# A change to a kernel

A Trainium2 kernel in raw Bass. Each change is traced through the code before it is run; then its result is given, and at the end why.

## The inputs

From the reference program:

~~~python
D_MODEL = 1024
BATCH = 1
SEQ = 512
DEPTH = 1
CHUNK = 64
Q_BLOCK = 128
HEAD_DIM = 64
H_DIFF = 4
H_FOX = 6
H_CHUNK = 6
N_PREV_CHUNKS = 8
REL_CLIP = 128
D_FF = 2816
CONV_WIDTH = 3
PLE_DIM = 256
EPS = 1e-6
NEG_INF = -1e30
W_DIFF = H_DIFF * HEAD_DIM
W_FOX = H_FOX * HEAD_DIM
W_CHUNK = H_CHUNK * HEAD_DIM
MIX_WIDTH = W_DIFF + W_FOX + W_CHUNK
IN_SIZES = (W_DIFF,) * 5 + (W_FOX,) * 3 + (H_FOX,) + (W_CHUNK,) * 3
IN_COLS = sum(IN_SIZES)
IN_SPLITS = tuple(int(c) for c in np.cumsum(IN_SIZES)[:-1])
ALIBI_SLOPES = tuple(2.0 ** (-8.0 * (h + 1) / H_DIFF) for h in range(H_DIFF))
SSD_EXPAND = 2
D_SSD = SSD_EXPAND * D_MODEL
SSD_HEADDIM = 64
SSD_HEADS = D_SSD // SSD_HEADDIM
SSD_GROUPS = 8
SSD_STATE = 128
SSD_CONV = 4
SSD_CHUNK = 128
D_XBC = D_SSD + 2 * SSD_GROUPS * SSD_STATE
POOL_WINDOWS = (2, 4, 8, 16)
POOL_GROUPS = len(POOL_WINDOWS)
D_POOL = D_MODEL
POOL_GDIM = D_POOL // POOL_GROUPS
N_BRANCHES = 2
N_EXPERTS = 64
TOP_K = 8
N_EXPERT_GROUPS = 8
def setup_inputs(seed=0):
    out = dict(first_inputs(seed))
    for name, value in second_inputs(seed + 1).items():
        if name != "x":
            out[name + "_2"] = value
    return out
def setup_inputs(seed=0):
    import zlib
    import numpy as np
    out = dict(_drawn_inputs(seed))
    spreads = {}
    factors = {'rel_bias': 3.892,
     'ln_ple': 3.96,
     'norm_mix_g_2': 6.093,
     'conv_b_2': 48.312,
     'D_skip_2': 64.0,
     'ssd_norm_g_2': 51.416,
     'pool_scale_2': 20.559,
     'final_norm_g_2': 7.783,
     'conv_b': 3.03,
     'norm_ffn_g_2': 8.0,
     'router_bias_2': 8.0}
    for name, (base, spread) in spreads.items():
        noise = np.random.default_rng([zlib.crc32(name.encode()), seed]).standard_normal(out[name].shape)
        drawn = base * np.exp(spread * noise) if base else spread * noise
        out[name] = __import__('jax').numpy.asarray(drawn.astype(out[name].dtype))
    for name, factor in factors.items():
        out[name] = (out[name] * factor).astype(out[name].dtype)
    return out
~~~

## The kernel

This version passes the check below. Parts that the changes do not touch are left out, as marked.

~~~python
import math
from contextlib import ExitStack
import concourse.bass as bass
from concourse import mybir
P = 128
T = 512
D = 1024
KD = D // P
TT = T // P
HD = 64
N_DIFF, N_FOX, N_CHUNK = 4, 6, 6
HEADS = N_DIFF + N_FOX + N_CHUNK
FF = 2816
FT = FF // P
# ... lines 15 to 23 left out
FE = 256
# ... lines 25 to 38 left out
def places(sizes):
    at, found = 0, {}
# ... lines 41 to 46 left out
NSLOT = 3
PANEL = KD * 512
RING = NSLOT * PANEL
ARENA = 25648
# ... lines 51 to 56 left out
def two_blocks(nc, A, out_T, u_rows, y_rows):
# ... lines 58 to 63 left out
    with ctx:
# ... lines 65 to 67 left out
        def S(name):
            if name not in sems:
                sems[name] = ctx.enter_context(nc.semaphore(name))
            return sems[name]
# ... lines 72 to 85 left out
        arena = sb("arena", [P, RING + ARENA])
        banks = [ctx.enter_context(nc.psum_tensor(f"bank{i}", [P, 512], f32)) for i in range(8)]
        NORM = 7
        def lay(first, **shapes):
            made = {}
            for name, shape in shapes.items():
                n = 1
                for s in shape:
                    n *= s
                assert first + n <= RING + ARENA, (name, first + n - RING - ARENA)
                v = arena[:, first:first + n]
                if len(shape) == 2:
                    v = v.rearrange("p (a b) -> p a b", b=shape[1])
                if len(shape) == 3:
                    v = v.rearrange("p (a b c) -> p a b c", b=shape[1], c=shape[2])
                made[name] = v
                first += n
            made["end"] = first
            return made
# ... lines 105 to 123 left out
        SUMS = {name: 3 * n - 2 for n, name in enumerate(("n1", "n2", "n3", "n4", "n5", "n6"))}
        att = lay(RING, qk=(20, T), V=(TT, D))
        TABLES = RING + 20 * T + TT * D
# ... lines 127 to 129 left out
        att.update(lay(F8_AT, F8=(T,)))
        att.update(lay(Z_HIGH_AT, tab_chunk=(N_CHUNK, T)))
        att.update(lay(PT2_AT, pt2=(TT, T)))
        att.update(lay(PANEL + KD * N_CHUNK * HD, tab_diff=(2, T)))
        assert PANEL + KD * N_CHUNK * HD + 2 * T <= 2 * PANEL
        fgt = lay(PT2_AT + 2 * T, x=(T,), l=(T,))
        T_AT = [KD * N_CHUNK * HD, KD * N_CHUNK * HD + T, F8_AT - 2 * T, F8_AT - T,
                2 * PANEL + KD * (N_FOX * HD + N_FOX), PT2_AT + TT * T]
        assert T_AT[1] + T <= PANEL and T_AT[4] + T <= 3 * PANEL and T_AT[5] + T <= RING + ARENA
        def t_tile(m):
            return arena[:, T_AT[m % 6]:T_AT[m % 6] + T]
# ... lines 141 to 145 left out
        ffn = lay(RING, hid=(FT, T), cv=(6, T), sg=(2, T), ada=(2, T))
        split_at = arena_at + 4 * ffn["end"]
        def rounded(name, shape, at):
            return nc.alloc_sbuf_tensor_at(name, shape, f32r, offset=at)
        z_x_high = rounded("z_x_high", [P, KD, T], arena_at + 4 * TABLES)
        z_w_high = [rounded("z_w_high0", [P, KD * (N_FOX * HD + N_FOX)], arena_at + 4 * Z_HIGH_AT),
                    rounded("z_w_high1", [P, KD * 2 * P], arena_at + 4 * PT2_AT),
                    rounded("z_w_high2", [P, KD * N_CHUNK * HD], arena_at + 4 * PANEL)]
        x_high = rounded("x_high", [P, KD, T], split_at)
        w_high = rounded("w_high", [P, 2, 2 * KD * P], split_at + 4 * KD * T)
        x_low = rounded("x_low", [P, KD, T], hn_at)
        w_low = rounded("w_low", [P, NSLOT, PANEL], arena_at)
        w_low_flat = rounded("w_low_flat", [P, NSLOT * PANEL], arena_at)
        in2_high = rounded("in2_high", [P, 2, PANEL // 2], arena_at + 4 * 2 * PANEL)
        hid_low = rounded("hid_low", [P, FT, T], arena_at + 4 * RING)
# ... lines 161 to 167 stand in the diff
                   a=(T,), acs=(T,))
        cum_parts = rounded("cum_parts", [P, T], arena_at + 4 * mix["end"])
        cum_high = rounded("cum_high", [P, T], arena_at + 4 * (dtk["end"] + 6 * (PAD + T) + 2 * PAD))
        CUM_PICK = rounded("cum_pick", [P, SH], small_at + 4 * 120)
        ssd = lay(dtk["end"], zs=(4, T), xs=(4, T), B=(2, T), C=(2, T), xtok=(2, 3 * P),
                  xdt=(2, 2 * P), xdec=(2, 2 * P), CB=(2, P), Ex=(2, HPG * P), L=(2, HPG * P),
                  CE=(2, HPG * P), state=(HPG * HD,), carry=(HPG * HD,))
        ssd["th"] = sq[:, 2:4, :]
        late = lay(dtk["end"], gs=(16, T), tmp=(2, T), y_sq=(4, T))
        Y_SQ, Y_INV = late["y_sq"], sq[:, 2:4, :]
        late["end"] = dtk["end"] + 18 * T
        in2_x = [rounded(f"in2_x{k}", [P, T], at) for k, at in enumerate(
            [shp_at + 4 * SHAPES[name][0] for name in ("dist", "causal", "chunked")] +
            [sq_at, sq_at + 4 * T, arena_at + 4 * ssd["end"], inv_at + 4 * T, inv_at])]
        wo_x_high = rounded("wo_x_high", [P, KD, T], arena_at + 4 * RING)
        wo_w_high = [rounded("wo_w_high0", [P, KD, 2 * P], arena_at + 4 * TABLES),
                     rounded("wo_w_high1", [P, KD, 2 * P], arena_at + 4 * (RING + 20 * T))]
        ple_x_high = rounded("ple_x_high", [P, KD, T], arena_at + 4 * ple["end"])
        yn_low = rounded("yn_low", [P, 16, T], arena_at + 4 * RING)
        yn_high = [rounded("yn_high0", [P, 2, T], arena_at + 4 * (dtk["end"] + 16 * T)), rounded("yn_high1", [P, KD, T], hn_at)]
        br_high = rounded("br_high", [P, 4, D], arena_at + 4 * 2 * PANEL)
        pooled_low = rounded("pooled_low", [P, KD, T], arena_at + 4 * (RING + 16 * T))
        pooled_high = [rounded("pooled_high0", [P, 4, T], sq_at), rounded("pooled_high1", [P, 2, T], inv_at),
                       rounded("pooled_high2", [P, 2, T], arena_at + 4 * (late["end"] + 2 * KD * P))]
        mixed_high = rounded("mixed_high", [P, KD, T], arena_at + 4 * (RING + 2 * KD * P))
        ple_w_high = [rounded(f"ple_w_high{i}", [P, KD, 2 * P], at)
                      for i, at in enumerate((split_at + 4 * (FT - 8) * T, arena_at + 4 * (ple["end"] + 12 * T)))]
        late_w_high = [rounded("late_w_high0", [P, KD, 2 * P], arena_at + 4 * late["end"]),
                       rounded("late_w_high1", [P, KD, 2 * P], arena_at + 4 * RING)]
        y_rows = nc.dram_tensor("y_halves", (2 * Y_ROWS, D), f32, kind="Internal").ap()
        moe = lay(0, gu=(4, 2 * KD * FE), dn=(4, 2 * D))
        moe.update(lay(4 * KD * FE, ut=(TT, D), choice=(TT, TOP, E), prod=(TT, TOP, E)))
        assert moe["end"] == 8 * KD * FE
        moe.update(lay(8 * KD * FE + 4 * D, OHb=(2, TOP, 2 * MAX_BLOCKS), OHs=(2, TOP, P)))
        assert moe["end"] == 8 * KD * FE + 8 * D
        moe.update(lay(moe["end"], sgu=(KD, 512), sdn=(2, D)))
        assert moe["end"] <= late["end"]
        moe.update(lay(moe["end"], ssg=(2, FE), sup=(2, FE), shid=(2, FE), shT=(2, 2 * P), sc=(TT, E), ch=(TT, E), mk=(TT, E),
# ... lines 206 to 215 left out
        moe["zero"] = moe["dn"][:, 0, 0:D]
        inv_flat = inv.rearrange("p a n -> p (a n)")
        PLAN_COLS, _ = places([(name, 1) for name in ("lane", "pos", "free", "pairs", "minus", "half", "back", "expert", "last",
                                                      "new", "first", "needed", "key", "fourth", "fourths", "runs")] +
                              [("bstart", E), ("junk", E), ("order", P), ("in1", TT * TOP), ("in2", TT * TOP),
                               ("in3", TT * TOP), ("at", TT * TOP)])
        def pcol(name):
            at, width = PLAN_COLS[name]
            return inv_flat[:, at:at + width]
# ... lines 225 to 230 left out
        acc = [lay(n * TT * D, acc=(TT, D))["acc"] for n in range(2)]
        moe.update(lay(late["end"] + 2 * KD * P, g2=(D,)))
# ... lines 233 to 246 left out
        PRODUCTS, _ = places([("z", N_QK + 3 * TT + 1), ("wo", KD), ("up", 2 * FT), ("down", 12), ("ple", 2 * KD),
                              ("x", 9), ("pool", KD), ("ssd", 6 * SG), ("gates", 16), ("ssd_out", 15 + KD),
                              ("pool_out", KD), ("wo2", KD), ("router", 1)])
        PRODUCTS = {name: first for name, (first, _) in PRODUCTS.items()}
        ACT_MADE = {name: n + 1 for n, name in enumerate(("lam_exp", "fg_ln", "c_act", "expA", "dt_ln", "dtp_done",
                                                          "tok_done", "g2_row", "scores", "sc_done"))}
        PE_MADE = {name: n + 1 for n, name in enumerate(("tok_ready", "g2_spread", "sc_ready", "counted", "runs_counted",
                                                         "plan_in_rows"))}
        PREPARED = {"halved": 0, "lam_dot": 1, "subln": 3, "neg_lam": 4, "tables": 5}
        PANELS = []
        SLOT_OF, BEFORE, latest = [], [], [-1] * NSLOT
        HALF = PANEL // 2
        SLOT_AT = [s * PANEL for s in range(NSLOT)] + [s * HALF for s in range(4)]
        def slot(i, w):
            v = arena[:, SLOT_AT[SLOT_OF[i]]:SLOT_AT[SLOT_OF[i]] + KD * w]
            return v.rearrange("p (k n) -> p k n", n=w)
        def rows(W, k0, k1, c0, c1):
            return W[k0 * P:k1 * P, c0:c1].rearrange("(k p) n -> p k n", p=P)
        def add_panel(copies, semaphore, value, chosen=None, after=None):
            i = len(PANELS)
            s = latest.index(min(latest)) if chosen is None else chosen
            SLOT_OF.append(s)
            BEFORE.append([latest[s]] if after is None else after)
            if s < NSLOT:
                latest[s] = i
            PANELS.append(([(slot(i, w)[:, 0:b - a, d0:d0 + c1 - c0], rows(W, a, b, c0, c1))
                            for W, a, b, c0, c1, w, d0 in copies], semaphore, value))
            return i
        def one(W, k0, k1, c0, c1):
            return [(W, k0, k1, c0, c1, c1 - c0, 0)]
        Z_PANELS = [(0, 256), (256, 512), (512, 768), (768, 1024), (1024, 1280), (1280, 1536), (1536, 1792),
# ... lines 278 to 281 left out
        for pn, (c0, c1) in enumerate(Z_PANELS):
            if pn in V_PANELS:
                if pn == FORGET_PANEL:
                    Z_GROUPS.append(("fg", pn, V_PANELS[pn][1], N_FOX))
# ... lines 286 to 288 left out
            add_panel(one(A["w_in"], 0, KD, c0, c1), S("product"), PRODUCTS["z"] + len(Z_GROUPS))
        FORGET = [kind for kind, *_ in Z_GROUPS].index("fg")
# ... lines 291 to 296 left out
        for kind, *_ in Z_GROUPS:
            if kind == "qk":
                n_qk += 1
                Z_FREED.append((S("qk_done"), n_qk))
            else:
                n_v += 1
                Z_FREED.append((S("v_done"), n_v))
        wo_panel = len(PANELS)
        for half in range(2):
            add_panel(one(A["w_out"], 0, KD, 512 * half, 512 * half + 512), S("product"), PRODUCTS["wo"] + 4 * half + 4,
                      1 + half, [len(Z_PANELS) - 1])
        up_panels, ada_panels, down_panels = [], [], []
        mlp_slots = sorted(range(NSLOT), key=lambda s: latest[s])
        ada_slot = mlp_slots.pop()
        def add_ada_panel():
            m = len(ada_panels)
            ada_panels.append(add_panel(one(A["w_ada"], 0, KD, 512 * m, 512 * m + 512), S("ada_sum"), KD * (m + 1), ada_slot))
        for q in range(FT // 2):
            up_panels.append(add_panel([(A["w_up"], 0, KD, 256 * q, 256 * q + 256, 512, 0),
                                        (A["w_up"], 0, KD, FF + 256 * q, FF + 256 * q + 256, 512, 256)],
# ... lines 317 to 323 stand in the diff
                                             S("product"), PRODUCTS["down"] + 2 * len(down_panels) + 2))
# ... lines 325 to 330 stand in the diff
        w_in2 = A["w_in_2"]
        IN2 = []
        def add_half_panel(copies, value):
            n = len(IN2)
            IN2.append(add_panel(copies, S("product"), value, NSLOT + n % 4, [latest[n // 2]] if n < 4 else [IN2[n - 4]]))
        for c0, c1, v in ((6144, 6304, 2), (6304, 6560, 4), (6560, 6816, 6), (6816, 6944, 7), (6944, 7200, 9)):
            add_half_panel(one(w_in2, 0, KD, c0, c1), PRODUCTS["x"] + v)
        pool_panel = len(PANELS)
        add_half_panel(one(A["pool_w"], 0, KD, 0, 256), PRODUCTS["pool"] + KD)
# ... lines 340 to 348 left out
        IN2_TILES = [(u, i) for u, unit in enumerate(IN2_UNITS) for i in range(len(unit[2]))]
# ... lines 350 to 352 left out
        SSD_TILE, GATE_TILE = 9, 9 + 6 * SG
        last = {s: [i for i in IN2 if SLOT_OF[i] == NSLOT + s][-1] for s in range(4)}
        FREED = {0: [last[0], last[1]], 1: [last[2], last[3]]}
        br_panel = len(PANELS)
        for n in range(4):
            add_panel(one(A["w_br_ssd"], 4 * n, 4 * n + 4, 0, D), S("product"),
                      PRODUCTS["ssd_out"] + (4 * n + 4 if n < 3 else 15 + KD), 1 - n % 2, FREED[1 - n] if n < 2 else None)
        bp_panel = len(PANELS)
        for half in range(2):
            add_panel(one(A["w_br_pool"], 0, KD, 512 * half, 512 * half + 512), S("product"),
                      PRODUCTS["pool_out"] + 4 * half + 4, 1 - half)
        wo2_panel = len(PANELS)
        for half in range(2):
            add_panel(one(A["w_out_2"], 0, KD, 512 * half, 512 * half + 512), S("product"), PRODUCTS["wo2"] + 4 * half + 4,
                      2 - half, [br_panel + 3] if half == 0 else None)
        router_panel = add_panel(one(A["w_router"], 0, KD, 0, E), S("product"), PRODUCTS["router"] + 1, 0)
        ARRIVED, counted = [], [0] * len(SLOT_AT)
        for i, (copies, _, _) in enumerate(PANELS):
            counted[SLOT_OF[i]] += 16 * len(copies)
            ARRIVED.append(counted[SLOT_OF[i]])
        W_UNITS, _ = places([("z", len(Z_PANELS)), ("wo", 4), ("up", FT), ("down", 12), ("ple", 4), ("in2", len(IN2_UNITS)),
                             ("br", 16), ("pool_out", 4), ("wo2", 4)])
        W_UNITS = {name: first for name, (first, _) in W_UNITS.items()}
        W_LOW, _ = places([("z", len(Z_PANELS)), ("wo", 4), ("up", FT), ("down", 12), ("ple", 4), ("in2", len(IN2_TILES)),
                           ("br", 16), ("pool_out", 4), ("wo2", 4)])
        W_LOW = {name: first for name, (first, _) in W_LOW.items()}
        def in2_part(u, of):
            n, width, _ = IN2_UNITS[u]
            if of == "whole":
                return slot(IN2[n], width)
            at = SLOT_AT[SLOT_OF[IN2[n]]]
            v = in2_high[:, u % 2, :] if of == "high" else w_low_flat[:, at:at + HALF]
            return v[:, 0:KD * width].rearrange("p (k n) -> p k n", n=width)
        def in2_tile(j, of):
            u, i = IN2_TILES[j]
            c, width = IN2_UNITS[u][2][i]
            return in2_part(u, of)[:, :, c:c + width]
        def up_columns(pair, parts):
            return parts.rearrange("p k (t c) -> p k t c", t=2)[:, :, :, P * (pair % 2):P * (pair % 2) + P]
        def z_weights(pn, of):
            n = Z_PANELS[pn][1] - Z_PANELS[pn][0]
            v = {"whole": arena[:, SLOT_OF[pn] * PANEL:(SLOT_OF[pn] + 1) * PANEL], "high": z_w_high[2 if pn == len(Z_PANELS) - 1 else (pn + 1) % 2],
                 "low": w_low[:, SLOT_OF[pn], :]}[of]
            return v[:, 0:KD * n].rearrange("p (k n) -> p k n", n=n)
        def up_high(pair):
            return w_high[:, pair % 2, :].rearrange("p (k t c) -> p k t c", t=2, c=P)
        def up_low(pair):
            return up_columns(pair, w_low[:, SLOT_OF[up_panels[pair // 2]], :].rearrange("p (k n) -> p k n", n=512))
        DOWN_UNITS = [(down_panels[3 * half + n], k0, k1, 4 * half + 2 * pair)
                      for half in range(2) for n, (k0, k1) in enumerate(DOWN_K) for pair in range(2)]
        def unit_weights(j, of):
            pn, k0, k1, t = DOWN_UNITS[j]
            if of == "high":
                return down_high[:, j % 2, :].rearrange("p (k n) -> p k n", n=2 * P)[:, 0:k1 - k0, :]
            panel = slot(pn, 512) if of == "whole" else w_low[:, SLOT_OF[pn], :].rearrange("p (k n) -> p k n", n=512)
            return panel[:, 0:k1 - k0, P * (t % 4):P * (t % 4) + 2 * P]
# ... lines 409 to 424 left out
        def hidden_high(k):
            return hid_high[k // 8 > 0][:, k if k < 8 else k - 8, :]
        def panel_here(eng, i):
            eng.wait_ge(S(f"panel_in_slot{SLOT_OF[i]}"), ARRIVED[i])
# ... lines 429 to 456 left out
        def table(hh, qt):
            if hh < N_DIFF:
                whole = att["tab_diff"][:, hh % 2, :]
            elif hh < N_DIFF + N_FOX:
                whole = const("causal")
            else:
                whole = att["tab_chunk"][:, hh - N_DIFF - N_FOX, :]
# ... lines 464 to 466 left out
        def _(sp):
            for i, (copies, _, _) in enumerate(PANELS):
# ... lines 469 to 471 left out
                for j in BEFORE[i]:
                    if j >= 0:
                        sp.wait_ge(PANELS[j][1], PANELS[j][2])
# ... lines 475 to 478 left out
                for dst, src in copies:
                    sp.dma_start(dst, src).then_inc(S(f"panel_in_slot{SLOT_OF[i]}"), 16)
            sp.wait_ge(S("mixed"), 3 * KD)
            sp.dma_start(moe["sgu"][:, :, 0:FE], A["ws_gate"].rearrange("(k p) n -> p k n", p=P)).then_inc(S("shared_in"), 16)
            sp.dma_start(moe["sgu"][:, :, FE:2 * FE], A["ws_up"].rearrange("(k p) n -> p k n", p=P)).then_inc(S("shared_in"), 16)
            sp.dma_start(moe["sdn"], A["ws_down"].rearrange("(k p) n -> p k n", p=P)).then_inc(S("shared_in"), 16)
# ... lines 485 to 488 left out
            def load(m, of, name, through, k, dst):
# ... lines 490 to 494 left out
                sp.dma_start(dst[:, bass.ds(lane, 1), :].rearrange("p a f -> p (a f)"),
                             A[name][bass.ds(e, 1)].rearrange("a (p k) n -> p (a k n)", k=k)).then_inc(S(f"{name}_in"), 16)
# ... lines 497 to 510 left out
            for m in range(2):
                of = run(m)
                load_up(m, of)
                load_down(m, of)
# ... lines 515 to 519 left out
            with sp.Fori(4, runs) as m:
                of = run(m)
                load_up(m, of)
                load_down(m, of)
# ... lines 524 to 529 left out
            for tt in range(TT):
                for half, (done, value) in enumerate((("norm_out", KD * NORM_OUT["n6"]), ("half_out", 0))):
# ... lines 532 to 536 left out
        def _(pool_eng):
            pool_eng.dma_start(cols[:, :], A["cols"]).then_inc(S("cols_in"), 16)
            first_tables, behind = SHAPES["dist"][0], SHAPES["inv_count"][0]
            for c0, c1 in ((0, first_tables), (behind, N_SHAPES)):
                pool_eng.dma_start(shp[:, c0:c1], A["shape_consts"][:, c0:c1]).then_inc(S("shp_in"), 16)
# ... lines 542 to 544 left out
            pool_eng.dma_start(shp[:, first_tables:behind], A["shape_consts"][:, first_tables:behind])\
                    .then_inc(S("shp_in"), 16)
            for pn in range(len(Z_PANELS)):
                pool_eng.wait_ge(S("w_high"), pn + 1)
                if pn == 0:
                    for k in range(0, KD, 2):
                        pool_eng.tensor_tensor(z_weights(0, "low")[:, k:k + 2, :], z_weights(0, "whole")[:, k:k + 2, :],
                                               z_weights(0, "high")[:, k:k + 2, :].bitcast(f32), ALU.subtract)\
                                .then_inc(S("w_low" if k == KD - 2 else "first_low"), 1)
                    continue
                pool_eng.tensor_tensor(z_weights(pn, "low"), z_weights(pn, "whole"), z_weights(pn, "high").bitcast(f32),
                                       ALU.subtract).then_inc(S("w_low"), 1)
            pool_eng.wait_ge(S("product"), PRODUCTS["z"] + len(Z_GROUPS))
            for f in range(N_CHUNK):
                pool_eng.dma_start(att["tab_chunk"][:, f, :], A["rel_rows"][f]).then_inc(S("rel_in"), 16)
            def low_weights(name, *units):
                for u in units or range(4):
                    pool_eng.wait_ge(S("w_high"), W_UNITS[name] + u + 1)
                    if name == "wo" and u == 0:
                        for k in range(KD):
                            pool_eng.wait_ge(S("probs_done"), 28 + 8 * (k // 2) + k % 2)
                            ins = pool_eng.tensor_tensor(square_weights(name, 0, "low")[:, k, :],
                                                         square_weights(name, 0, "whole")[:, k, :],
                                                         square_weights(name, 0, "high")[:, k, :].bitcast(f32), ALU.subtract)
                        ins.then_inc(S("w_low"), 1)
                        continue
                    pool_eng.tensor_tensor(square_weights(name, u, "low"), square_weights(name, u, "whole"),
                                           square_weights(name, u, "high").bitcast(f32), ALU.subtract)\
                            .then_inc(S("w_low"), 1)
            low_weights("wo")
            for pair in range(FT):
                w = up_columns(pair, slot(up_panels[pair // 2], 512))
                pool_eng.wait_ge(S("w_high"), W_UNITS["up"] + pair + 1)
# ... lines 578 to 597 stand in the diff
            for j, (u, i) in enumerate(IN2_TILES):
                pool_eng.wait_ge(S("w_high"), W_UNITS["in2"] + u + 1)
                pool_eng.tensor_tensor(in2_tile(j, "low"), in2_tile(j, "whole"), in2_tile(j, "high").bitcast(f32),
                                       ALU.subtract).then_inc(S("w_low"), 1)
            for k in range(16):
                pool_eng.wait_ge(S("w_high"), W_UNITS["br"] + k + 1)
                pool_eng.tensor_tensor(br_weights(k, "low"), br_weights(k, "whole"), br_weights(k, "high").bitcast(f32),
                                       ALU.subtract).then_inc(S("w_low"), 1)
                if k >= KD:
# ... lines 607 to 609 left out
            low_weights("pool_out")
            low_weights("wo2")
# ... lines 612 to 676 left out
        def _(pe):
# ... lines 678 to 688 left out
            def high_pass(out, w_high, w_low, x_high, ready=None):
                for k in range(KD):
                    if ready is not None:
                        ready(k)
                    nc.tensor.matmul(out, w_high(k), x_high(k), start=k == 0, stop=False)
                    nc.tensor.matmul(out, w_low(k), x_high(k), start=False, stop=False)
# ... lines 695 to 702 left out
            def staged_product(t, tile, x_high, x_low, first):
# ... lines 704 to 707 left out
                if t == 0:
                    for n in range(2):
                        out, w_high, w_low = tile(n)
                        high_pass(out, w_high, w_low, x_high, ready if n == 0 else None)
                out, w_high, w_low = tile(t)
# ... lines 713 to 716 left out
            def square_tile(name, bank_of):
                def tile(t):
                    high, low = (square_weights(name, t // 2, of)[:, :, P * (t % 2):P * (t % 2) + P] for of in ("high", "low"))
# ... lines 720 to 753 left out
            for t, (kind, pn, c, width) in enumerate(Z_GROUPS[:FORGET]):
# ... lines 755 to 758 left out
                high, low = z_weights(pn, "high"), z_weights(pn, "low")
# ... lines 760 to 775 left out
            def late_part(t, k0, k1):
                kind, pn, c, width = Z_GROUPS[t]
                high, low = z_weights(pn, "high"), z_weights(pn, "low")
# ... lines 779 to 800 left out
            def scores(v):
                for j in range(UNITS[2 * v][3]):
                    for half in range(2):
                        hh, qt, first, n = UNITS[2 * v + half]
                        m = first + j
                        W = P * (qt + 1)
# ... lines 807 to 900 left out
            for i in range(2 * FT):
                pair = i // 2
                pe.wait_ge(S("w_low"), W_LOW["up"] + pair + 1)
                if i >= 6:
                    pe.wait_ge(S("taps"), 2 * (i - 5))
                high, low = up_high(pair), up_low(pair)
                staged_product(i, lambda n: (banks[n % 6][:, :], lambda k: high[:, k, n % 2, :], lambda k: low[:, k, n % 2, :]),
                               lambda k: x_high[:, k, :], lambda k: x_low[:, k, :], 2 * KD).then_inc(S("product"), 1)
                if i % 4 == 1 and i > 8:
                    ada_columns(i // 4 - 2)
            ada_columns(FT // 2 - 2)
            def first_down(k):
                pe.wait_ge(S("hid_high"), k + 1)
                pe.wait_ge(*((S("w_low"), W_LOW["down"] + 1) if k == KD - 1 else (S("down_low"), k + 1)))
# ... lines 915 to 960 stand in the diff
                pe.wait_ge(S("w_low"), W_LOW["in2"] + j + 1)
                high, low = in2_tile(j, "high"), in2_tile(j, "low")
                split_product(out, lambda k: high[:, k, :], lambda k: low[:, k, :], lambda k: in2_x[k][:, :],
                              lambda k: x_low[:, k, :]).then_inc(S("product"), 1)
            def in2_first(n):
                high, low = in2_tile(n, "high"), in2_tile(n, "low")
                return banks[n][0:SH if n == 0 else P, :], lambda k: high[:, k, :], lambda k: low[:, k, :]
            for i in range(9):
                if i >= 6:
                    pe.wait_ge(S("x_copied"), i - 5)
                if i < 2:
# ... lines 972 to 974 left out
                    continue
# ... lines 976 to 982 left out
            panel_here(pe, pool_panel)
# ... lines 984 to 996 left out
            def project_part(i, k0, k1):
                if k0 == 0:
                    pe.wait_ge(*s_freed(i - 2))
                    pe.wait_ge(S("w_low"), W_LOW["in2"] + SSD_TILE + i + 1)
                high, low = in2_tile(SSD_TILE + i, "high"), in2_tile(SSD_TILE + i, "low")
                for k in range(k0, k1):
                    for n, (w, x) in enumerate(((high, in2_x[k][:, :]), (high, x_low[:, k, :]), (low, in2_x[k][:, :]))):
                        ins = nc.tensor.matmul(banks[i % 2][:, :], w[:, k, :], x, start=k == 0 and n == 0,
                                               stop=k == KD - 1 and n == 2)
                if k1 == KD:
# ... lines 1007 to 1078 left out
            def br_rounded(k, tiles):
                high, low = br_weights(k, "high"), br_weights(k, "low")
# ... lines 1081 to 1110 left out
            for t in range(KD):
# ... lines 1112 to 1115 left out
                out, w_high, w_low = square_tile("pool_out", lambda n: n)(t)
                split_product(out, w_high, w_low, pooled_high_tile, lambda k: pooled_low[:, k, :]).then_inc(S("product"), 1)
# ... lines 1118 to 1191 left out
                nc.tensor.matmul(banks[3][:, 0:TT * E], const("before"), sel, start=True, stop=False)
# ... lines 1193 to 1254 left out
            def block_up(b, p):
                needed = loads_needed(b)
                pe.wait_ge(S("xT_done"), b * 2 + 2)
                for part, name in enumerate(("we_gate", "we_up")):
                    pe.wait_ge(S(f"{name}_in"), needed)
                    for k in range(KD):
                        for c in range(2):
                            at = (part * KD + k) * FE
# ... lines 1263 to 1271 left out
            def block_down(b, p):
# ... lines 1273 to 1275 left out
                for half in range(2):
                    pe.wait_ge(S("y_copied"), b * 2 + (2 * TT + half - 1))
                    for k in range(2):
                        for c in range(2):
                            at = k * D + 512 * half
# ... lines 1281 to 1311 left out
        def _(act):
# ... lines 1313 to 1315 left out
            def z_high_part(pn):
                if pn < len(Z_PANELS):
# ... lines 1318 to 1320 left out
                    nc.scalar.activation(z_weights(pn, "high"), z_weights(pn, "whole"), ACT.Copy)\
                      .then_inc(S("w_high"), 1)
# ... lines 1323 to 1344 left out
            def rounded_tiles(name, out):
                for k in range(KD):
                    act.wait_ge(S("norm_out"), KD * NORM_OUT[name] + k + 1)
                    nc.scalar.activation(out[:, k, :], hn[:, k, :], ACT.Copy).then_inc(S("x_high"), 1)
# ... lines 1349 to 1405 left out
            def transposed(u):
                W = P * (UNITS[u][1] + 1)
# ... lines 1408 to 1412 left out
                nc.scalar.activation(pt_slot(u)[:, 0:W], banks[4 + u % 2][:, 0:W], ACT.Copy).then_inc(S("pt_done"), 1)
            def heads_out(pair):
                act.wait_ge(S("o_ready"), TT * pair + TT)
                nc.scalar.activation(hn[:, pair, :], banks[6 + pair % 2][:, :], ACT.Copy).then_inc(S("o_done"), 1)
            def high_weights(name, u, *free):
                if u % 2 == 0:
                    panel_here(act, {"wo": wo_panel, "ple": gate_panel, "pool_out": bp_panel, "wo2": wo2_panel}[name] + u // 2)
                if free:
                    act.wait_ge(*free)
                nc.scalar.activation(square_weights(name, u, "high"), square_weights(name, u, "whole"), ACT.Copy)\
                  .then_inc(S("w_high"), 1)
            def round_heads(pair):
                act.wait_ge(*((S("qk_done"), N_QK + pair + 1) if pair < N_DIFF // 2 else (S("o_done"), pair + 1)))
                nc.scalar.activation(wo_x_high[:, pair, :], hn[:, pair, :], ACT.Copy).then_inc(S("x_high"), 1)
# ... lines 1427 to 1452 left out
            def high_part(pair):
                panel_here(act, up_panels[pair // 2])
                if pair >= 2:
                    act.wait_ge(S("product"), PRODUCTS["up"] + 2 * (pair - 1))
                nc.scalar.activation(up_high(pair), up_columns(pair, slot(up_panels[pair // 2], 512)), ACT.Copy)\
                  .then_inc(S("w_high"), 1)
# ... lines 1459 to 1469 left out
            def gate(p):
                act.wait_ge(S("taps"), 2 * (2 * p) + 2)
                if p >= 2:
                    act.wait_ge(S("hid_done"), p - 1)
                nc.scalar.activation(ffn["sg"][:, p % 2, :], ffn["cv"][:, 2 * (p % 3), :], ACT.Silu)\
                  .then_inc(S("sg_done"), 1)
            for p in range(FT):
                for part in range(2):
                    i = 2 * p + part
                    act.wait_ge(S("product"), PRODUCTS["up"] + i + 1)
                    if p >= 3:
                        act.wait_ge(S("hid_done"), p - 2)
                    ch = FT * part + p
                    nc.scalar.activation(ffn["cv"][:, i % 6, :], banks[i % 6][:, :], ACT.Identity,
                                         scale=col("conv_w", 2 * 2 * FT + ch), bias=col("conv_b", ch))\
                      .then_inc(S("tap2"), 1)
                if p >= 1:
                    gate(p - 1)
                if p + 2 < FT:
                    high_part(p + 2)
            def unit_high(j):
                if j % 2 == 0:
                    panel_here(act, DOWN_UNITS[j][0])
                act.wait_ge(S("product"), PRODUCTS["down"] + max(j - 1, 0))
                nc.scalar.activation(unit_weights(j, "high"), unit_weights(j, "whole"), ACT.Copy)\
# ... lines 1495 to 1507 stand in the diff
                if j == 9:
                    squares("n3", after_down, 0, 4)
            high_weights("ple", 0)
            squares("n3", after_down, 4)
            high_weights("ple", 1)
            rounded_tiles("n3", ple_x_high)
            for t in range(KD):
                if t in (2, 4):
                    high_weights("ple", t // 2 + 1, S("product"), PRODUCTS["ple"] + 2 * t)
                act.wait_ge(S("product"), PRODUCTS["ple"] + 2 * t + 1)
                if t >= 2:
                    act.wait_ge(S("ple_mul"), t - 1)
                nc.scalar.activation(ple["gt"][:, t % 2, :], banks[2 * (t % 3)][:, :], ACT.Sigmoid)\
# ... lines 1521 to 1524 left out
            def in2_high_part(u):
                panel_here(act, IN2[IN2_UNITS[u][0]])
                if u >= 2:
                    act.wait_ge(S("product"), IN2_DONE[u - 2])
                nc.scalar.activation(in2_part(u, "high"), in2_part(u, "whole"), ACT.Copy).then_inc(S("w_high"), 1)
            act.wait_ge(S("product"), PRODUCTS["ple"] + 2 * KD)
# ... lines 1531 to 1549 left out
            for i in range(1, 9):
# ... lines 1551 to 1553 left out
                nc.scalar.activation(pool["x"][:, (i - 1) % 2, PAD:PAD + T], banks[i % 6][:, :], ACT.Copy)\
# ... lines 1555 to 1563 left out
            nc.scalar.activation(cum_parts[2 * SH:3 * SH, :], cum_high[0:SH, :].bitcast(f32), ACT.Copy)
            nc.scalar.activation(dtk["tok"], banks[6][:, 0:TT * 96].rearrange("p (c n) -> p c n", n=96),
                                 ACT.Copy).then_inc(S("act_made"), 1)
            for t in range(KD):
                act.wait_ge(S("product"), PRODUCTS["pool"] + t + 1)
                act.wait_ge(S("product"), PRODUCTS["pool"] + 2 * (t // 2) + 2)
                nc.scalar.activation(mix["pooled"][:, t, :], banks[t % 6][:, :], ACT.Copy,
# ... lines 1571 to 1579 left out
            def read_tile(i):
# ... lines 1581 to 1602 left out
                waiting.append((i, buf))
            def copy_gate(t, bank):
                act.wait_ge(S("product"), PRODUCTS["gates"] + t + 1)
                nc.scalar.activation(gate_tile(t), banks[bank][:, :], ACT.Copy).then_inc(S("gs_copied"), 1)
# ... lines 1607 to 1637 left out
            def br_high_part(k):
# ... lines 1639 to 1643 left out
                nc.scalar.activation(br_weights(k, "high"), br_weights(k, "whole"), ACT.Copy).then_inc(S("w_high"), 1)
            def yn_high_part(k):
# ... lines 1646 to 1650 left out
                nc.scalar.activation(yn_high_tile(k), mix["yn"][:, k, :], ACT.Copy).then_inc(S("y_high"), 1)
# ... lines 1652 to 1688 left out
            for k in range(KD):
                act.wait_ge(S("mixed"), KD + 2 * k + 2)
                nc.scalar.activation(mixed_high[:, k, :], hn[:, k, :], ACT.Copy).then_inc(S("x_high"), 1)
# ... lines 1692 to 1698 left out
            nc.scalar.activation(moe["g2"][:, 512:D], banks[2][:, :], ACT.Copy).then_inc(S("act_made"), 1)
# ... lines 1700 to 1702 left out
            def row_tiles(tt):
                for half in range(2):
                    act.wait_ge(S("ut_ready"), 2 * tt + half + 1)
                    columns = moe["ut"][:, tt, :].rearrange("p (k r) -> p k r", k=KD)
                    nc.scalar.activation(columns[:, :, HD * half:HD * half + HD],
                                         banks[4 + (2 * tt + half) % 4][:, :].rearrange("p (r k) -> p k r", k=KD),
                                         ACT.Copy).then_inc(S("ut_done"), 1)
# ... lines 1710 to 1724 left out
            def shared_hidden(tt):
# ... lines 1726 to 1728 left out
                nc.scalar.activation(moe["shT"][:, tt % 2, :], banks[2][:, 0:2 * P], ACT.Copy).then_inc(S("sh_hT"), 1)
            def shared_out(tt):
                if tt >= 2:
                    act.wait_ge(S(f"shared_stored{tt % 2}"), 16)
                for half in range(2):
                    act.wait_ge(S("sh_y"), 2 * tt + half + 1)
                    nc.scalar.activation(moe["sy"][:, tt % 2, 512 * half:512 * half + 512],
                                         banks[4 + (2 * tt + half) % 4][:, :], ACT.Copy).then_inc(S("y_copied"), 1)
# ... lines 1737 to 1788 left out
        def _(dve):
# ... lines 1790 to 1869 left out
            def logits(u):
                hh, qt, first, n = UNITS[u]
                W = P * (qt + 1)
# ... lines 1873 to 1880 left out
            def probabilities(u):
                hh, qt, m, n = UNITS[u]
                W = P * (qt + 1)
# ... lines 1884 to 1937 left out
            def ada_rows(m):
                panel_here(dve, ada_panels[m])
# ... lines 1940 to 1952 left out
            for i in range(2 * FT):
                p, part = divmod(i, 2)
                ch = FT * part + p
                cv, u = ffn["cv"][:, i % 6, :], banks[i % 6]
                dve.wait_ge(S("tap2"), i + 1)
                for back in (1, 2):
                    nc.vector.scalar_tensor_tensor(cv[:, back:T], u[:, 0:T - back],
                                                   col("conv_w", (2 - back) * 2 * FT + ch), cv[:, back:T],
                                                   ALU.mult, ALU.add).then_inc(S("taps"), 1)
                    dve.wait_ge(S("taps"), 2 * i + back)
                if part == 1:
                    dve.wait_ge(S("sg_done"), p + 1)
                    nc.vector.tensor_tensor(ffn["hid"][:, p, :], ffn["sg"][:, p % 2, :], cv, ALU.mult)\
# ... lines 1966 to 1973 stand in the diff
                ada_rows(m)
            for half in range(2):
                for t in range(4 * half, 4 * half + 4):
                    if t in (4, 6):
                        for k in {4: (1, 2, 3), 6: (4, 5)}[t]:
                            add_squares("n3", k)
                    dve.wait_ge(S("product"), PRODUCTS["down"] + 6 * half + 5 + t % 4 // 2)
                    nc.vector.tensor_tensor(h[:, t, :], h[:, t, :], banks[t % 7][:, :], ALU.add)\
                      .then_inc(S("h_done"), 1)
                if half == 0:
                    dve.wait_ge(S("ada_columns"), 2 * N_ADA)
                    nc.vector.tensor_tensor(mod[:, :], banks[NORM][:, 0:N_ADA * KD], col("b_ada", 0, N_ADA * KD),
                                            ALU.add).then_inc(S("mod_done"), 1)
            apply_norm("n3", lambda k: col("ln_ple", k), "out")
            low_parts(ple_x_high, 3 * KD)
            for t in range(KD):
                if 2 <= t < 7:
                    add_squares("n4", t - 1)
                dve.wait_ge(S("gt_done"), t + 1)
                dve.wait_ge(S("product"), PRODUCTS["ple"] + 2 * t + 2)
                nc.vector.tensor_tensor(ple["tmp"][:, t % 2, :], ple["gt"][:, t % 2, :], banks[2 * (t % 3) + 1][:, :],
                                        ALU.mult).then_inc(S("ple_mul"), 1)
                dve.wait_ge(S("ple_mul"), t + 1)
                nc.vector.tensor_tensor(h[:, t, :], h[:, t, :], ple["tmp"][:, t % 2, :], ALU.add)\
# ... lines 1998 to 2049 left out
            taps = 0
# ... lines 2051 to 2056 left out
            def read_tile(i):
                nonlocal taps
# ... lines 2059 to 2072 left out
                for back in (1, 2, 3):
# ... lines 2074 to 2077 left out
                    dve.wait_ge(S("s_taps"), taps)
                if waiting:
                    xbc_silu()
                waiting.append((4 * g + j, buf))
# ... lines 2082 to 2176 left out
                nc.vector.tensor_tensor(late["tmp"][:, t % 2, :], banks[t][:, :], gate_tile(KD + t), ALU.mult)\
                  .then_inc(S("mixed"), 1)
                dve.wait_ge(S("mixed"), KD + 2 * t + 1)
                nc.vector.tensor_tensor(hn[:, t, :], hn[:, t, :], late["tmp"][:, t % 2, :], ALU.add)\
# ... lines 2181 to 2290 left out
            counted_step(nc.vector.tensor_copy(pcol("at"), block_i[:, :]))
# ... lines 2292 to 2295 left out
                step(nc.vector.tensor_scalar(pcol(f"in{j}"), pcol("at"), pcol("fourths"), None, ALU.is_ge))
# ... lines 2297 to 2300 left out
            step(nc.vector.scalar_tensor_tensor(blk, pcol("at"), 2.0, blk, ALU.mult, ALU.add))
# ... lines 2302 to 2408 left out
def kernel(**inputs):
# ... lines 2410 to 2451 left out
    feed, A = {}, {}
    for name, a in arrays.items():
        feed[f"in_{name}"] = np.ascontiguousarray(a)
        A[name] = nc.dram_tensor(f"in_{name}", a.shape, mybir.dt.from_np(a.dtype), kind="ExternalInput").ap()
# ... lines 2456 to 2461 left out
~~~

## The check

Each version is built for the chip and then run in the instruction-level simulator with its race detector on. The run must end, and the outputs must be finite and agree with the reference within bounds. A version can fail by a data race, a semaphore race, a deadlock, NaN or inf, wrong values, a read of memory that it has not written, or a refusal by the build. The simulator fills memory that was never written with NaN and refuses most reads of bytes that still belong to an earlier tile. The race detector takes semaphore waits and drains, with what follows from them, as order. Queue order serves between TensorE's matmuls and transposes, except in the row-tile case below; on another engine it does not order a compute instruction's write after an earlier compute instruction's read, whatever the distance. It also counts as data races, when nothing orders them, two engines on one PSUM bank and 32-partition quadrant, reads included; two matmuls from different row tiles of one tiling mode into one bank and quadrant; and two Pool instructions in which different Q7 cores both read or both write the same 16 partitions, the cores being counted from each operand's start partition. A wait on an engine's compute instruction covers its earlier compute instructions. Most reads of SBUF or PSUM bytes last written under another tensor's name are refused, padding included.

## Change 1, to the kernel above

~~~diff
--- before.py
+++ after.py
@@ -161,7 +161,7 @@
         hid_high = [rounded("hid_high0", [P, 8, T], arena_at + 4 * (RING + FT * T)),
                     rounded("hid_high1", [P, FT - 8, T], split_at)]
         down_high = rounded("down_high", [P, 2, 2 * KD * P], hn_at)
-        ple = lay(RING, pT=(2, T), gt=(2, T), tmp=(2, T))
+        ple = lay(RING + 2 * T, gt=(2, T), tmp=(2, T))
         mix = lay(RING, yn=(16, T), pooled=(KD, T))
         dtk = lay(mix["end"], dtp=(T,), tok=(TT, 96))
         pool = lay(dtk["end"], x=(2, PAD + T), s=(4, PAD + T), head=(2, PAD), raw=(T,), ab=(T,), l=(T,),
@@ -317,7 +317,8 @@
                                        S("product"), PRODUCTS["up"] + 4 * q + 4, mlp_slots[q % 2]))
             if q >= 1:
                 add_ada_panel()
-        DOWN_K = [(0, 8), (8, 16), (16, 22)]
+        DOWN_K = [(8, 16), (0, 8), (16, 22)]
+        HID_ORDER = [k for k0, k1 in DOWN_K for k in range(k0, k1)]
         for half in range(2):
             for k0, k1 in DOWN_K:
                 down_panels.append(add_panel(one(A["w_down"], k0, k1, 512 * half, 512 * half + 512),
@@ -325,6 +326,9 @@
                 if half == 0 and k0 != DOWN_K[1][0]:
                     add_ada_panel()
         proj_panel = add_panel(one(A["w_ple_proj"], 0, 2, 0, D), S("product"), PRODUCTS["ple"] + 2 * KD)
+        at = SLOT_AT[SLOT_OF[proj_panel]] + 2 * D
+        P_T = arena[:, at:at + 2 * T].rearrange("p (k n) -> p k n", n=T)
+        PANELS[proj_panel][0].append((P_T, rows(A["p_T"], 0, 2, 0, T)))
         gate_panel = len(PANELS)
         for half in range(2):
             add_panel(one(A["w_ple_gate"], 0, KD, 512 * half, 512 * half + 512), S("product"), PRODUCTS["ple"] + 8 * half + 8)
@@ -578,20 +582,18 @@
                 pool_eng.tensor_tensor(up_low(pair), w, up_high(pair).bitcast(f32), ALU.subtract)\
                         .then_inc(S("w_low"), 1)
             for j in range(len(DOWN_UNITS)):
-                pool_eng.wait_ge(S("w_high"), W_UNITS["down"] + j + 1)
+                if j > 0:
+                    pool_eng.wait_ge(S("w_high"), W_UNITS["down"] + j + 1)
                 if j == 0:
-                    pool_eng.wait_ge(S("hid_done"), FT)
                     for k in range(KD):
+                        pool_eng.wait_ge(*((S("w_high"), W_UNITS["down"] + 1) if k == KD - 1 else (S("down_high"), k + 1)))
                         pool_eng.tensor_tensor(unit_weights(0, "low")[:, k, :], unit_weights(0, "whole")[:, k, :],
                                                unit_weights(0, "high")[:, k, :].bitcast(f32), ALU.subtract)\
                                 .then_inc(S("w_low" if k == KD - 1 else "down_low"), 1)
                     continue
                 pool_eng.tensor_tensor(unit_weights(j, "low"), unit_weights(j, "whole"),
                                        unit_weights(j, "high").bitcast(f32), ALU.subtract).then_inc(S("w_low"), 1)
-            low_weights("ple", 0)
-            pool_eng.wait_ge(S("product"), PRODUCTS["down"] + 12)
-            pool_eng.dma_start(ple["pT"], A["p_T"].rearrange("(k p) n -> p k n", p=P)).then_inc(S("p_in"), 16)
-            low_weights("ple", 1, 2, 3)
+            low_weights("ple")
             pool_eng.wait_ge(S("product"), PRODUCTS["ple"] + 2 * KD)
             pool_eng.memset(pool["x"][:, :, 0:PAD], 0.0).then_inc(S("pads"), 1)
             pool_eng.memset(pool["s"][:, :, 0:PAD], 0.0).then_inc(S("pads"), 1)
@@ -915,46 +917,49 @@
             for j, (pn, k0, k1, t0) in enumerate(DOWN_UNITS):
                 if j > 0:
                     pe.wait_ge(S("w_low"), W_LOW["down"] + j + 1)
+                if j == 0:
+                    high, low = (unit_weights(0, of) for of in ("high", "low"))
+                    for k in range(KD):
+                        first_down(k)
+                        for t in (0, 1):
+                            for w in (high, low):
+                                nc.tensor.matmul(banks[t][:, :], w[:, k, P * t:P * t + P], hidden_high(k0 + k),
+                                                 start=k == 0 and w is high, stop=False)
+                    for t in (0, 1):
+                        for k in range(KD):
+                            pe.wait_ge(S("hid_low"), k + 1)
+                            ins = nc.tensor.matmul(banks[t][:, :], high[:, k, P * t:P * t + P], hid_low[:, k0 + k, :],
+                                                   start=False, stop=False)
+                    ins.then_inc(S("product"), 1)
+                    continue
                 for t in (t0, t0 + 1):
-                    if t == 7 and k0 == 0:
+                    if t == 7 and k0 == DOWN_K[0][0]:
                         pe.wait_ge(S("h_done"), KD + 1)
-                    if j == 0:
-                        w = [unit_weights(0, of)[:, :, P * t:P * t + P] for of in ("high", "low")]
-                        high_pass(banks[t][:, :], lambda k: w[0][:, k, :], lambda k: w[1][:, k, :], hidden_high,
-                                  first_down if t == 0 else None)
-                        continue
                     for k in range(k0, k1):
                         if t == 0:
-                            pe.wait_ge(S("hid_low"), k + 1)
+                            pe.wait_ge(S("hid_low"), HID_ORDER.index(k) + 1)
                         w_high_k, w_low_k = (unit_weights(j, of)[:, k - k0, P * (t - t0):P * (t - t0) + P]
                                              for of in ("high", "low"))
                         for n, (w, x) in enumerate(((w_high_k, hidden_high(k)), (w_high_k, hid_low[:, k, :]),
                                                     (w_low_k, hidden_high(k)))):
-                            ins = nc.tensor.matmul(banks[t % 7][:, :], w, x, start=k == 0 and n == 0,
-                                                   stop=k == FT - 1 and n == 2)
-                if j == 0:
-                    for t in (0, 1):
-                        for k in range(KD):
-                            pe.wait_ge(S("hid_low"), k + 1)
-                            ins = nc.tensor.matmul(banks[t][:, :], unit_weights(0, "high")[:, k, P * t:P * t + P],
-                                                   hid_low[:, k, :], start=False, stop=False)
+                            ins = nc.tensor.matmul(banks[t % 7][:, :], w, x, start=k == HID_ORDER[0] and n == 0,
+                                                   stop=k == HID_ORDER[-1] and n == 2)
                 ins.then_inc(S("product"), 1)
                 if j in (4, 5):
                     ada_columns(FT // 2 - 1 + j - 4)
             pe.wait_ge(S("mod_done"), 1)
             norm_sums("n3", ("sum", 6, 7))
             norm_spread("n3")
-            pe.wait_ge(S("p_in"), 16)
             for t in range(KD):
-                panel_here(pe, proj_panel)
                 pe.wait_ge(S("w_low"), W_LOW["ple"] + t // 2 + 1)
                 if t >= 3:
                     pe.wait_ge(S("h_done"), 2 * KD + t - 2)
                 staged_product(t, square_tile("ple", lambda n: 2 * (n % 3)), lambda k: ple_x_high[:, k, :],
                                lambda k: x_low[:, k, :], 3 * KD).then_inc(S("product"), 1)
+                panel_here(pe, proj_panel)
                 v = slot(proj_panel, D)
                 product(banks[2 * (t % 3) + 1][:, :], lambda k: v[:, k, P * t:P * t + P],
-                        lambda k: ple["pT"][:, k, :], 2).then_inc(S("product"), 1)
+                        lambda k: P_T[:, k, :], 2).then_inc(S("product"), 1)
             norm_sums("n4", ("sum", 6, 7))
             norm_spread("n4")
             def in2_product(j, out):
@@ -1495,13 +1500,19 @@
                   .then_inc(S("w_high"), 1)
             def hidden_parts(k0, k1):
                 for k in range(k0, k1):
-                    act.wait_ge(S("hid_done"), FT)
+                    act.wait_ge(S("hid_done"), FT if k < 8 else k + 1)
                     nc.scalar.activation(hidden_high(k), ffn["hid"][:, k, :], ACT.Copy).then_inc(S("hid_high"), 1)
-            unit_high(0)
-            gate(FT - 1)
+            panel_here(act, DOWN_UNITS[0][0])
+            act.wait_ge(S("product"), PRODUCTS["up"] + 2 * FT)
+            for k in range(KD):
+                if k == 2:
+                    gate(FT - 1)
+                nc.scalar.activation(unit_weights(0, "high")[:, k, :], unit_weights(0, "whole")[:, k, :], ACT.Copy)\
+                  .then_inc(S("w_high" if k == KD - 1 else "down_high"), 1)
+                hidden_parts(8 + k, 9 + k)
+            unit_high(1)
             hidden_parts(0, 8)
-            unit_high(1)
-            hidden_parts(8, FT)
+            hidden_parts(16, FT)
             after_down = lambda k: (S("h_done"), KD + k + 1)
             for j in range(2, len(DOWN_UNITS)):
                 unit_high(j)
@@ -1966,8 +1977,8 @@
                       .then_inc(S("hid_done"), 1)
                 if i % 4 == 0 and i >= 4:
                     ada_rows(i // 4 - 1)
-            for k in range(FT):
-                dve.wait_ge(S("hid_high"), k + 1)
+            for n, k in enumerate(HID_ORDER):
+                dve.wait_ge(S("hid_high"), n + 1)
                 nc.vector.tensor_tensor(hid_low[:, k, :], ffn["hid"][:, k, :], hidden_high(k).bitcast(f32),
                                         ALU.subtract).then_inc(S("hid_low"), 1)
             for m in (FT // 2 - 1, FT // 2):
~~~

### Trace

1. The diff, hunk by hunk.
   - `ple` loses `pT` and starts at `RING + 2 * T`.
   - `DOWN_K` becomes (8,16), (0,8), (16,22); `HID_ORDER` is new.
   - `P_T` goes into the proj panel's slot, as a second copy of that panel.
   - Pool: the unit 0 low parts drop the `hid_done` wait and wait `down_high`; the `p_in` DMA goes.
   - PE: unit 0 interleaves banks 0 and 1; start and stop follow `HID_ORDER`; `p_in` goes and `panel_here(proj_panel)` moves.
   - ACT: unit 0 is rounded k by k, interleaved with hidden tiles 8..15; `gate(FT - 1)` sits at k == 2.
   - DVE: `hid_low` is made in `HID_ORDER`.

2. `ple`: `gt` was at RING+2T and still is, and `tmp` and `end` are unchanged, so `ple_x_high` and `ple_w_high` do not move. Closed by arithmetic.

3. `P_T`: a slot is 8·512 = 4096 floats. The projection takes 2·1024 = 2048 and `P_T` takes [2048, 3072), which is inside. `PANELS[...][0]` is a list, so the append works. `ARRIVED` is computed later from `16 * len(copies)`, which counts 32 for this panel. SP's loop issues both copies behind the same `BEFORE` waits, and the slot is freed at `PRODUCTS["ple"] + 2 * KD`, after the last read. The bytes are written under `arena` and read under `arena`. PE calls `panel_here(pe, proj_panel)` before its first read of `v` and `P_T`. This place holds.

4. Panel bookkeeping: `k0 != DOWN_K[1][0]` now compares with 0, which is still the second entry, so ada panels are again added after the first and third. The panels' product values stay at 2, 4, ..., 12. Unit list: j=0 (8..16, t0=0), j=1 (t0=2), j=2 (0..8, t0=0), j=4 (16..22), j=6 (8..16, t0=4), j=7 (t0=6). Bank 0 at t=7 is first met at j=7, with k0 == 8, where `h_done` is waited. For t=2 start falls on k=8 and stop on k=21. For t=0 and 1 start is in the j=0 block at local k=0 with `w is high`, and stop is at k=21. Each group starts once and stops once.

5. Semaphore `down_high`: ACT increments it for k=0..6 (7 counts), and k=7 goes to `w_high`. Pool waits k+1 = 1..7, then `W_UNITS["down"] + 1`. Could Pool overwrite `whole[:, k]` before ACT has read it? ACT's k-th increment follows that read, so this is ordered. The dropped `hid_done` wait protected no byte that Pool touches: Pool touches the panel slot and `down_high` only.

6. Hidden tile order: ACT makes 8..15, 0..7, 16..21, and `HID_ORDER` is the same. DVE waits n+1 for the n-th: n=0 is tile 8, n=8 is tile 0, n=21 is tile 21. PE in j=0 waits `hid_low` 1..8 for tiles 8..15. In j=2, tile 0 waits index 8 + 1 = 9, and in j=4, tile 21 waits 22. All match. `hid_low[:, k, :]` lies on `hid[:, k, :]`, and DVE writes it after ACT's read through `hid_high`.

7. Does ACT overwrite something live? `hid_high1` tiles 0..7 lie on `x_high` (8T at `split_at`), and `down_high` lies on `x_low` (`hn_at`). ACT waits `PRODUCTS["up"] + 2 * FT`, so PE's reads of both are over. `hid_high0` (tiles 0..7) lies exactly on `cv` and `sg`, 6T + 2T; those tiles wait `hid_done` FT = 22, which follows the last DVE read of both. Ordered.

8. Deadlock? Before `gate(21)` ACT waits `hid_done` 9 and 10, which need `sg_done` 10, given long before. `gate(21)` waits taps 2·42+2 = 86 and `hid_done` 20. Then 22 becomes reachable before `hidden_parts(0, 8)`. No cycle.

9. PSUM at the start of unit 0. Product i uses `banks[i % 6]`: i=42 is bank 0, i=43 is bank 1. ACT reads each bank for `tap2` and DVE reads it again: `scalar_tensor_tensor(cv[:, back:T], u[:, 0:T - back], ...)`. DVE's taps counts are 85 and 86 for i=42, 87 and 88 for i=43. Unit 0's first matmul writes `banks[0]`, and shortly after `banks[1]`, with start. What orders them behind DVE's reads?

10. PE's waits, in order. The last up product, i=43, waits taps 2·38 = 76, which covers i up to 37. `ada_columns(FT // 2 - 2)` is ada_columns(9); its body is left out, but the rows it concerns are made by DVE's `ada_rows(9)`, issued at i=40, before i=42. Then `first_down(0)` waits `hid_high` 1 and `down_low` 1.

11. `hid_high` 1 now comes from ACT's `hidden_parts(8, 9)`, whose wait is `hid_done` 9 (p=8, i=17). ACT's earlier instructions include `tap2` for 42 and 43, so ACT's own bank reads are covered. Its latest DVE knowledge is from `gate(20)`: taps 2·40+2 = 82, which is i=40. At p=21 it waited `hid_done` 19 (i=37).

12. `down_low` 1 comes from Pool, which waits `down_high` 1, an ACT instruction just before, with the same knowledge. Pool no longer waits `hid_done` 22 either. Thus nothing carries taps 85 or 86 to PE before it writes bank 0 at local k=0.

13. Bank 1: it is also written at local k=0, with DVE's reads for i=43 (taps 87, 88) pending. Even `hid_high` 3, behind `gate(21)`, carries only taps 86. The first wait that covers 88 is `hid_done` 22 in `hidden_parts(0, 8)`, which is `hid_high` 9 and is not waited by local k=0..7. Formerly `hid_high` 1 itself stood behind `hid_done` FT, and Pool's first low part too.

14. The Trainium skill's PSUM page says that TensorE writing and VectorE reading one bank and quadrant at once is a collision, and that semaphores must guard by bank. All four quadrants are shared here. The reads for i=42 and 43 are unordered with the start matmuls of unit 0.

15. Weighing: panels, counts, aliases and start/stop flags hold. The lost edge is missing on every schedule in happens-before terms: DVE's reads of banks 0 and 1 against PE's first down matmuls. If the timing also crossed, conv taps would read down sums, but the unordered access is met first. The forecast is a data race on PSUM banks 0 and 1.

Verdict before the run: it fails with a data race (chance of passing: 5 in 100).

### Result

The version failed with a data race.

~~~text
PsumBankConflict: PSUM bank conflict (core 0): PE WRITE(bank0) and the earlier DVE READ(bank0) both use PSUM bank 0, partitions 0-31, and nothing orders them: the earlier instruction is DVE instruction #632 and engine PE is only synchronized with DVE instructions through #628.
Prior Instruction I-13083 : DVE TensorScalarPtr wait:S[tap2]>=43 out=[dt.float32@arena_set+23553:[[37936, 128], [1, 511]]] in=[dt.float32@bank0_set:[[512, 128], [1, 511]], dt.float32@cols_set+89:[[810, 128], [1, 1]], dt.float32@arena_set+23553:[[37936, 128], [1, 511]]] op0=AluOpType.mult reverse0=False op1=AluOpType.add reverse1=False apply_transpose=False is_tensor_scalar_addr=False is_scalar_tensor_tensor=True is_tensor_tensor_scan=False negate_second_output=False  update:S[taps]++1
Current Instruction I-4421 :  PE Matmult wait:S[down_low]>=1 out=[dt.float32@bank0_set:[[512, 128], [1, 512]]] in=[dt.float32r@hid_high1_61_set:[[7168, 128], [1, 512]], dt.float32r@down_high_62_set:[[4096, 128], [1, 128]]] start_tensor_calc=True stop_tensor_calc=False tile_size=(128, 128) tile_position=(0, 0) 
~~~

## Trying a fix

Step 13 found this fault, with steps 9 to 12. PE's bank0 start matmul, released by down_low>=1, meets DVE's tap read behind tap2>=43, instruction #632; PE is synchronized only through #628. The lost order is taps 88, needed for bank 1 as well.

~~~diff
--- before.py
+++ after.py
@@ -920,4 +920,5 @@
                 if j == 0:
                     high, low = (unit_weights(0, of) for of in ("high", "low"))
+                    pe.wait_ge(S("taps"), 4 * FT)
                     for k in range(KD):
                         first_down(k)
~~~

There are 2 * FT products with two taps each, so the wait for 4 * FT = 88 follows every tap read, and through tap2 every ACT read of the six banks. The last taps need only products and gate(20), all issued without unit 0, so no cycle arises. Panel, hidden-tile and start/stop counts recount correctly. The main remaining risk is a second fault in the moved proj panel or in left-out lines. Chance of passing: 87 in 100.

The patched version passed the check.

The pass confirms that PE lacked the order behind DVE's last taps; the bank 1 conflict was never shown alone, and the patched version was not run on a chip. The patch cures the fault. Of the overlap that the bank rule allows with those taps, it gives up only bank 0's two matmuls at local k=0 beside taps 87 and 88, since bank 0 needs only 86. Waiting 86 before bank 0 and 88 before bank 1 would also serve. The forecast's "need only products and gate(20)" is false: ACT also waits `hid_done` 19 before the last `tap2`, and DVE runs `ada_rows(9)` first. The body of `ada_rows` is partly left out, so that it makes no cycle rests on the pass.

## Why change 1 failed

The Trainium skill's PSUM page gives the rule: TensorE and VectorE on one bank and quadrant at once is a collision, which the chip does not arbitrate. Before the change, `hidden_parts` waited `hid_done` FT for every tile, so `hid_high` 1 carried all the taps to PE, and Pool's first low part waited `hid_done` FT too. A chip is exposed whenever DVE lags; no chip run shows it.

The trace in hindsight. Steps 9 to 12 decided it: bank 0, i=42, and ACT's knowledge ending at taps 82. Step 13 has one false sentence: "The first wait that covers 88 is `hid_done` 22". PE meets `hid_low` 1 earlier, inside unit 0; DVE issues that instruction after taps 88, so it covers them. It still comes after the start matmuls at local k=0, so bank 1 is exposed as said. Step 10 rested partly on the left-out body of `ada_columns`; the message's #628 settles that it does not reach i=42. The patched version's pass also supports the panel, `P_T` and deadlock steps, in the simulator.

To carry over. When a consumer's start is moved ahead of a whole-stage wait such as `hid_done` FT, list which PSUM accesses of the other engines that wait also covered, and find the last such access, read or write, to each bank and quadrant that the new first matmuls write.
